# A change to a kernel

A Trainium2 kernel in raw Bass. Each change is traced through the code before it is run; then its result is given, and at the end why.

## The inputs

From the reference program:

~~~python
D_MODEL = 1024
BATCH = 1
SEQ = 256
DEPTH = 2
DEC_BATCH = 8
DEC_SEQ = 4
PAST_LEN = 2048
PAGE_SIZE = 128
N_A_LAYERS = (DEPTH + 1) // 2
N_B_LAYERS = DEPTH // 2
N_VRES = max(N_B_LAYERS - 1, 0)
CHUNK = 128
A_WIDTH = 2 * D_MODEL
A_GROUPS = 8
A_GROUP_DIM = A_WIDTH // A_GROUPS
HEAD_DIM = 64
N_HEADS = D_MODEL // HEAD_DIM
LORA_W = 64
LORA_A = 64
LORA_V = 32
LORA_G = 160
D_FF = 2816
N_EXPERTS = 8
TOP_K = 2
RMS_EPS = 1e-6
LN_EPS = 1e-5
GN_EPS = 64e-5
kernel_name = "gmlp_chunk_rwkv7_hybrid_step"
~~~

The reference program's inputs, by name, type and shape:

~~~text
x_prompt: float32 [1, 256, 1024]
x_sample: float32 [8, 4, 1024]
state_shift: float32 [1, 8, 1024]
state_wkv: float32 [1, 8, 16, 64, 64]
norm_mix_g: float32 [2, 1024]
norm_ffn_g: float32 [2, 1024]
norm_out_g: float32 [1024]
a_w_in: float32 [1, 1024, 4096]
a_b_in: float32 [1, 4096]
a_ln_g: float32 [1, 2048]
a_ln_b: float32 [1, 2048]
a_w_s: float32 [1, 8, 128, 128]
a_b_s: float32 [1, 8, 128]
a_w_out: float32 [1, 2048, 1024]
b_mu: float32 [1, 6, 1024]
b_w_rkv: float32 [1, 3, 1024, 1024]
b_w0: float32 [1, 1024]
b_w1: float32 [1, 1024, 64]
b_w2: float32 [1, 64, 1024]
b_a0: float32 [1, 1024]
b_a1: float32 [1, 1024, 64]
b_a2: float32 [1, 64, 1024]
b_v0: float32 [0, 1024]
b_v1: float32 [0, 1024, 32]
b_v2: float32 [0, 32, 1024]
b_g1: float32 [1, 1024, 160]
b_g2: float32 [1, 160, 1024]
b_k_k: float32 [1, 1024]
b_k_a: float32 [1, 1024]
b_r_k: float32 [1, 16, 64]
b_lnx_g: float32 [1, 1024]
b_lnx_b: float32 [1, 1024]
b_w_out: float32 [1, 1024, 1024]
f_w_gate: float32 [1, 1024, 2816]
f_w_up: float32 [1, 1024, 2816]
f_w_down: float32 [1, 2816, 1024]
m_router: float32 [1, 1024, 8]
m_w_gate: float32 [1, 8, 1024, 2816]
m_w_up: float32 [1, 8, 1024, 2816]
m_w_down: float32 [1, 8, 2816, 1024]
~~~

## The kernel

This version passes the check below. Parts that the changes do not touch are left out, as marked.

~~~python
from contextlib import ExitStack
import concourse.bass as bass
from concourse import mybir
ALU = mybir.AluOpType
ACT = mybir.ActivationFunctionType
AX_X = mybir.AxisListType.X
F32 = mybir.dt.float32
F32R = mybir.dt.float32r
I32 = mybir.dt.int32
U32 = mybir.dt.uint32
P = 128
D, DC = 1024, 8
NP_, NB, NS = 256, 8, 4
SMP = NB * NS
T = NP_ + SMP
TILES = ((0, 128), (128, 128), (256, 32))
AW, AC = 2048, 16
G = 8
FF, FC = 2816, 22
# ... lines 20 to 26 left out
SLOT = 2048
RING = 4
MRING = 8
ARENA = 49328
# ... lines 31 to 34 left out
def trunk_kernel(nc, a, out):
    with ExitStack() as ctx:
        def sb(name, shape, dt=F32):
            return ctx.enter_context(nc.sbuf_tensor(name, shape, dt))
        def sem(name):
            return ctx.enter_context(nc.semaphore(name))
        banks = [ctx.enter_context(nc.psum_tensor(f"bank{i}", [P, 512], F32)) for i in range(8)]
# ... lines 42 to 51 left out
        with nc.sbuf_tensor("arena", [P, ARENA], F32) as arena:
            pass
        with ExitStack() as ff:
            def sbf(name, shape, dt=F32R):
                return ff.enter_context(nc.sbuf_tensor(name, shape, dt))
            fring = sbf("fring", [P, RING, SLOT], F32)
            fhH, fhL = sbf("fhH", [P, FC, T]), sbf("fhL", [P, FC, T])
            sbf("skip_g", [P, 3456], F32)
            fxH, fxL = sbf("fxH", [P, DC, T]), sbf("fxL", [P, DC, T])
            fw = [(sbf(f"fwH{i}", [P, SLOT]), sbf(f"fwL{i}", [P, SLOT])) for i in range(FRING)]
            sgF = sbf("sgF", [P, 4, T], F32)
            hfF = sbf("hfF", [P, 4, T], F32)
        with ExitStack() as first:
            def sba(name, shape, dt=F32R):
                return first.enter_context(nc.sbuf_tensor(name, shape, dt))
            lowW = [sba(f"lowW{i}", [P, SLOT]) for i in range(RING)]
            inH, inL = sba("inH", [P, DC, T]), sba("inL", [P, DC, T])
            inW01 = [sba(f"inW{i}", [P, 1024]) for i in range(2)]
            onesR = sba("onesR", [P, P])
            sba("skip_a", [P, 128], F32)
            vH, vL = sba("vH", [P, AC, T]), sba("vL", [P, AC, T])
            bsH, bsL = sba("bsH", [P, G, T]), sba("bsL", [P, G, T])
            sba("skip_b", [P, 19200], F32)
            inW2 = sba("inW2", [P, 1024])
        with ExitStack() as second:
            def sbb(name, shape, dt=F32R):
                return second.enter_context(nc.sbuf_tensor(name, shape, dt))
            sbb("skip_c", [P, RING * SLOT], F32)
            outW0 = sbb("outW0", [P, SLOT])
            sbb("skip_d", [P, 256], F32)
# ... lines 82 to 87 stand in the diff
        ering = sb("ering", [P, MRING, SLOT])
        wH = sb("wH", [P, HRING, SLOT], F32R)
        wL = sb("wL", [P, HRING, SLOT], F32R)
        with nc.sbuf_tensor("hrow", [P, 4, D], F32) as hrow:
            hrow = hrow[:, 1:4, :]
        hH, hL = [sb(name, [P, FC, CAP], F32R) for name in ("hH", "hL")]
        with nc.sbuf_tensor("ytk", [P, 3, 2, D], F32) as ytk:
            pass
        rows2 = sb("xrow", [P, 2, D])
        xrow = rows2[0:CAP]
        xgH, xgL = [sb(name, [P, DC, 2 * CAP], F32R) for name in ("xgH", "xgL")]
        ytk_rest = sb("ytk_rest", [P, 4 * D - 4 * DC * CAP])
        emem = sb("emem", [P, 1024])
        xtk = sb("xtk", [P, 3, D])
        yS = sb("yS", [P, D])
# ... lines 103 to 108 left out
        def view(off, n, pattern=None, parts=P, mem=None, **kw):
            v = (arena if mem is None else mem)[0:parts, off:off + n]
            return v.rearrange(pattern, **kw) if pattern else v
        def tokens(off, chunks=DC):
            return view(off, chunks * T, "p (c t) -> p c t", c=chunks)
        def slot(i, pattern, parts=P, n=SLOT, off=0, **kw):
            return view(i * SLOT + off, n, pattern, parts=parts, **kw)
        B = [RING * SLOT + DC * T * k for k in range(10)]
        TOK = B[9] + DC * T
        CHN = TOK + 9 * D
# ... lines 119 to 128 left out
        hT = tokens(B[0])
        uT = tokens(B[3], AC)
        vT = tokens(B[5], AC)
        inW = [x.rearrange("p (k n) -> p k n", k=DC) for x in (*inW01, inW2)]
        outW = [x.rearrange("p (k n) -> p k n", k=AC) for x in (outW1, outW0, outW2)]
        lnG = view(B[7], AW)
        lnB = view(B[7] + AW, AW)
        bsB = tokens(B[9])
        vtok = view(TOK, 3 * AW, "p (i n) -> p i n", i=3)
        xtok = view(TOK + 3 * AW, 3 * D, "p (i n) -> p i n", i=3)
        wsT = view(CHN, G * P, "p (g t) -> p g t", g=G)
        wsraw = view(CHN + G * P, G * P, "p (g t) -> p g t", g=G)
        wsS = view(CHN + 2 * G * P, G * SMP, "p (g t) -> p g t", g=G)
        lnst = view(CHN + 2 * G * P + G * SMP, 3 * 4 * 6, "p (i q s) -> p i q s", i=3, q=4)
        lnmv = view(CHN + 2 * G * P + G * SMP + 72, 6, "p (i s) -> p i s", i=3)
        lnrs = view(CHN + 2 * G * P + G * SMP + 78, 6, "p (i s) -> p i s", i=3)
        xstat = view(CHN + 2 * G * P + G * SMP + 84, 9, "p (k i) -> p k i", k=3)
        xnrow = view(TOK, 3 * D, "p (i n) -> p i n", i=3)
        xsq = view(TOK + 3 * D, 3 * D, "p (i n) -> p i n", i=3)
        xxT, m0T, m1T = tokens(B[1]), tokens(B[2]), tokens(B[3])
# ... lines 149 to 155 stand in the diff
        t1T = tokens(B[0])
        rkT = tokens(B[2])
        bonT = tokens(B[3])
        yT = tokens(B[7])
        ysq = view(CHN + 1024, 4 * T, "p (c t) -> p c t", c=4)
        rstd = tokens(B[0])
        KtT, BtT = tokens(B[0]), tokens(B[9])
        tok = view(TOK, 9 * D, "p (m i n) -> p m i n", m=3, i=3)
        Vk, Kk, Bk = tok[:, 0], tok[:, 1], tok[:, 2]
        MS = view(0, RING * SLOT, "p (s i h t) -> p s i h t", s=4, i=2, h=H)
        KL, BL, KA, BA = range(4)
        XT = view(B[0], 2 * D, "p (i h t) -> p i h t", i=2, h=H)
        X = view(B[0] + 2048, D, "p (h t) -> p h t", h=H)
        T1 = view(B[0] + 3072, D, "p (f h t) -> p f h t", f=2, h=8)
        St = view(CHN, 2 * 512, "p (b c i) -> p b c i", b=2, c=DC)
# ... lines 171 to 188 left out
        nat = [view(o, 512, "p (b j) -> p b j", b=NB) for o in
               (B[9], B[9] + 512, B[9] + 1024, B[9] + 1536, CHN + 7680, CHN + 8192, B[0] + 5888, B[0] + 6400)]
        S0 = [view(o + 512 * q, 512, "p (b i) -> p b i", b=NB) for o in (B[6], B[0] + 2304) for q in range(4)]
        KBx = view(B[8], 2048, "p (k x b j) -> p k x b j", parts=2 * SMP, k=2, x=2, b=NB)
# ... lines 193 to 195 left out
        XTq, Xq, T1q = [view(B[0] + 4352 + 512 * k, 512, "p (h t) -> p h t", parts=2 * SMP, h=H) for k in range(3)]
        SB = slice(SMP, 2 * SMP)
        wkvo = view(CHN + 1024 + 4 * T, 512, "p (c j) -> p c j", c=DC)
        h3T = tokens(B[8])
        def eview(off, n, pattern=None, parts=P, **kw):
            return view(off, n, pattern, parts=parts, mem=emem, **kw)
# ... lines 202 to 225 left out
        S = {}
        for name in """const pool_order vec_in x_in wsS_in vec_ready tr_ready xt_ready sq_ready
            norm_sum rms_ready rinv_ready h_ready f_hi f_lo f_xh f_xl bias_lo sq_sum gr_ready ws_tr ws_copied ws_masked z_ready gelu_done
            v_tr v_evac v_aggr std_ready v_rstd v_norm mix_ready mix_done ao_ready ffg_ready ffu_ready
            sg_ready hf_ready fd_ready masks end_tr end_rows shift_out xx_ready mx_ready
            lo1_ready lo1_done lo2_ready lo2_done kvr_ready kvr_done kk_raw kk_sq kn_ready kn_root kk_chain
# ... lines 232 to 239 left out
        landed = [sem(f"landed{i}") for i in range(MRING)]
        W_LO, X_HI, X_LO = 40, AC, DC + AC
        pieces = []
        def piece(loads, sem_name, value):
            pieces.append((loads, sem_name, value))
        w_in = a["a_w_in"][0].rearrange("(k p) n -> p k n", p=P)
        for n in range(16):
            q = (n + 8) % 16
            piece([(lambda s: slot(s, "p (k n) -> p k n", k=DC), w_in[:, :, 256 * q:256 * q + 256])],
                  "z_ready", 2 * n + 2)
        w_ao = a["a_w_out"][0].rearrange("(k p) n -> p k n", p=P)
        for c in range(DC):
            piece([(lambda s: slot(s, "p (k n) -> p k n", k=AC), w_ao[:, :, P * c:P * c + P])],
# ... lines 253 to 255 left out
        for q in range(11):
            for w, name in ((w_g, "ffg_ready"), (w_u, "ffu_ready")):
                piece([(lambda s: fring[:, s, :].rearrange("p (k n) -> p k n", k=DC), w[:, :, 256 * q:256 * q + 256])],
                      "f_lo", W_LO + 2 * q + (name == "ffu_ready") + 1)
        w_d = a["f_w_down"][0].rearrange("(k p) n -> p k n", p=P)
        for c in range(DC):
            for hf in range(2):
                piece([(lambda s: fring[:, s, 0:11 * P].rearrange("p (k n) -> p k n", k=11),
                        w_d[:, 11 * hf:11 * hf + 11, P * c:P * c + P])], "f_lo", W_LO + 22 + 2 * c + hf + 1)
        piece([(lambda s: slot(s, "p (k n) -> p k n", n=DC * P, k=DC)[:, :, 0:LW], a["b_w1"][0].rearrange("(k p) n -> p k n", p=P)),
               (lambda s: slot(s, "p (k n) -> p k n", n=DC * P, k=DC)[:, :, LW:P], a["b_a1"][0].rearrange("(k p) n -> p k n", p=P))],
              "lo1_ready", 1)
        piece([(lambda s: slot(s, "p (k n) -> p k n", n=DC * LG, k=DC), a["b_g1"][0].rearrange("(k p) n -> p k n", p=P))],
              "lo1_ready", 2)
        piece([(lambda s: slot(s, None, parts=LW, n=D), a["b_w2"][0]),
               (lambda s: slot(s, None, n=D, off=D)[LW:P], a["b_a2"][0])], "lo2_ready", 16)
        for m, i in enumerate((1, 2, 0)):
            w = a["b_w_rkv"][0, i].rearrange("(k p) n -> p k n", p=P)
            for q in range(4):
                piece([(lambda s: slot(s, "p (k n) -> p k n", k=DC), w[:, :, 256 * q:256 * q + 256])],
                      "kvr_ready", 8 * m + 2 * q + 2)
        piece([(lambda s: slot(s, None, n=D), a["b_g2"][0, 0:P]),
               (lambda s: slot(s, None, parts=LG - P, n=D, off=D), a["b_g2"][0, P:LG])], "g_ready", DC)
        w = a["b_w_out"][0].rearrange("(k p) n -> p k n", p=P)
        for q in range(4):
            piece([(lambda s: slot(s, "p (k n) -> p k n", k=DC), w[:, :, 256 * q:256 * q + 256])],
                  "wo_ready", 2 * q + 2)
        sums, arrival = [0] * RING, []
        for n, (loads, _, _) in enumerate(pieces):
            sums[n % RING] += 16 * len(loads)
            arrival.append(sums[n % RING])
        dense = sums + [0] * (MRING - RING)
        F_GU, FPIECES = 24, 38
        def f_words(n):
            return SLOT if n < 22 else 11 * P
# ... lines 291 to 383 left out
        def expert_load(sp, rd, g):
# ... lines 385 to 398 left out
            sp.dma_start(dst, src).then_inc(landed[g % MRING], 16)
# ... lines 400 to 411 left out
        def bc(ap, axis, shape):
            return ap.unsqueeze(axis).to_broadcast(shape)
        block = ctx.enter_context(nc.Block())
        @block.sync
        def _(sp):
            sp.dma_start(xtok[:, 0, :], a["x_prompt"][0, 0:128, :]).then_inc(S["x_in"], 16)
            sp.dma_start(xtok[:, 1, :], a["x_prompt"][0, 128:256, :]).then_inc(S["x_in"], 16)
            sp.dma_start(xtok[0:SMP, 2, :], a["x_sample"].rearrange("b t d -> (b t) d")).then_inc(S["x_in"], 16)
            def stream(lo, hi):
                for n in range(lo, hi):
                    if n >= RING:
                        _, name, value = pieces[n - RING]
                        sp.wait_ge(S[name], value)
                    for dst, src in pieces[n][0]:
                        sp.dma_start(dst(n % RING), src).then_inc(landed[n % RING], 16)
# ... lines 427 to 437 stand in the diff
                sp.dma_start(nat[p], a["state_wkv"][0, :, 2 * p:2 * p + 2].rearrange("b h i j -> (h i) b j")) \
                    .then_inc(S["nat_in"], 16)
            for st in steps:
                if st == ("xl", 1, 5):
                    sp.wait_ge(S["t1_ready"], 20)
                    stream(len(pieces) - 5, len(pieces) - 4)
                if st == ("y", 3):
                    sp.wait_ge(S["y_ready"], 4)
                    stream(len(pieces) - 4, len(pieces) - 1)
                if st[0] == "q_st":
                    p = st[1]
                    q_wait(sp, "q_so", p)
                    sp.dma_start(out["wkv_sample"][0, :, 2 * p:2 * p + 2].rearrange("b h i j -> (h i) b j"), nat[p]) \
                        .then_inc(S["q_out"], 16)
            sp.wait_ge(S["end_rows"], 3)
            sp.dma_start(out["wkv_prompt"][0, 0].rearrange("(c h) i j -> (h i) c j", h=2), wkvo).then_inc(S["st_out"], 16)
            stream(len(pieces) - 1, len(pieces))
# ... lines 455 to 496 left out
        def _(pool):
# ... lines 498 to 552 left out
            step(g.tensor_tensor(id64, ident[:, 0:64], ident[:, 64:128], ALU.add))
            bm = bmask[0:SMP]
            step(g.memset(bm, 1.0))
            step(g.affine_select(out=bm, in_=bm, compare_op=ALU.is_ge, fill=0.0, base=0,
                                 pattern=[[-NS, NB]], channel_multiplier=1))
            step(g.affine_select(out=bm, in_=bm, compare_op=ALU.is_ge, fill=0.0, base=NS - 1,
                                 pattern=[[NS, NB]], channel_multiplier=-1))
            step(g.tensor_copy(bmask[SB], bm))
            step(g.memset(segm, 1.0))
            step(g.memset(segm[:, 0:NP_].rearrange("p (n s) -> p n s", s=CH)[:, :, 0:1], 0.0))
            g.memset(segm[:, NP_:T].rearrange("p (n s) -> p n s", s=NS)[:, :, 0:1], 0.0).then_inc(S["masks"], 1)
            norm_add(1, tokens(B[2]))
            norm_add(2, tokens(B[7]))
            pool.wait_ge(landed[WA % RING], arrival[WA])
            mu_wa = vec[:, col["b_mu"] + 24:col["b_mu"] + 40].rearrange("p (i k) -> p k i", i=2)
# ... lines 568 to 573 stand in the diff
            pool.wait_ge(S["rb_ready"], DC)
            g.tensor_copy(XT, bc(id64, 1, [P, 2 * H, 64]).rearrange("p (i h) t -> p i h t", i=2)).then_inc(S["masks"], 1)
            pool.wait_ge(S["masks"], 3)
            g.tensor_copy(XTq[SB], bc(id64[SB, SMP:2 * SMP], 1, [SMP, H, SMP])).then_inc(S["masks"], 1)
            def key_blocks(p):
                kk = Kk[0:2 * SMP, 2, P * p:P * p + P].rearrange("p (x j) -> p x j", x=2)
                g.tensor_tensor(KBx[:, p % 2], bc(kk, 2, [2 * SMP, 2, NB, HD]),
                                bc(bmask.unsqueeze(1), 3, [2 * SMP, 2, NB, HD]), ALU.mult).then_inc(S["q_pool"], 1)
                q_wait(pool, "q_kb", p)
            pool.wait_ge(S["masks"], 4)
            pool.wait_ge(S["bon_ready"], DC)
            for c in range(DC):
                g.tensor_scalar(bonT[:, c, :], bonT[:, c, :], vcol("b_lnx_b", c), None, ALU.add).then_inc(S["gn_add"], 1)
            pool.wait_ge(S["gn_add"], DC)
            pool.wait_ge(S["sc_ready"], 16)
# ... lines 589 to 625 left out
            norm_add(3, tokens(B[9]))
# ... lines 627 to 661 left out
        def _(act):
# ... lines 663 to 679 left out
            def a_raw(n):
                return slot((n // 2) % RING, "p (k n) -> p k n", k=DC)[:, :, P * (n % 2):P * (n % 2) + P]
            def a_w_high(n):
                if n % 2 == 0:
                    act.wait_ge(landed[(n // 2) % RING], arrival[n // 2])
                if n >= 3:
                    act.wait_ge(S["z_ready"], n - 2)
                nc.scalar.activation(inW[n % 3], a_raw(n), ACT.Copy).then_inc(S["f_hi"], 1)
            def o_w_high(c):
                act.wait_ge(landed[c % RING], arrival[16 + c])
# ... lines 690 to 695 left out
                nc.scalar.activation(outW[c % 3], slot(c % RING, "p (k n) -> p k n", k=AC), ACT.Copy) \
                    .then_inc(S["f_hi"], 1)
            nc.scalar.activation(onesR[:, :], ones[:, :], ACT.Copy)
            a_w_high(0)
            a_w_high(1)
            for c in range(DC):
                act.wait_ge(S["tr_ready"], c + 2)
                nc.scalar.activation(inH[:, c, :], banks[c][:, 0:T], ACT.Copy, scale=vcol("norm_mix_g", c)) \
# ... lines 704 to 709 left out
            for g_ in range(32):
# ... lines 711 to 713 left out
                if g_ == 28:
                    act.wait_ge(S["v_norm"], 3)
                    nc.scalar.activation(bsH[:, :, :], bsB, ACT.Copy).then_inc(S["std_ready"], 1)
# ... lines 717 to 727 left out
            def f_w_high(n):
                act.wait_ge(landed[(F_GU + n) % RING], arrival[F_GU + n])
# ... lines 730 to 737 left out
                nc.scalar.activation(fw[n % FRING][0][:, 0:w], fring[:, (F_GU + n) % RING, 0:w], ACT.Copy) \
                    .then_inc(S["f_hi"], 1)
            o_w_high(1)
            for c in range(AC):
# ... lines 742 to 744 left out
                nc.scalar.activation(vH[:, c, :], vP[:, c, :], ACT.Copy).then_inc(S["f_xh"], 1)
            for c in range(DC):
# ... lines 747 to 749 left out
                nc.scalar.activation(fxH[:, c, :], xT[:, c, :], ACT.Copy, scale=vcol("norm_ffn_g", c)) \
                    .then_inc(S["f_xh"], 1)
                norm_square(1, tokens(B[2]), c)
                if c == 5 or c == 6:
                    f_w_high(c - 5)
            for n in range(FPIECES):
                if n + 2 < FPIECES:
                    f_w_high(n + 2)
                if n == 26:
                    nc.scalar.activation(vecrows[:, 0, 0:1], eps[:, 0:1], ACT.Sqrt)
                if n == 0:
                    norm_root(1)
                if n and n % 2 == 0 and n <= 22:
                    for j in range(2):
                        m = n - 2 + j
                        act.wait_ge(S["hf_ready"], m + 1)
                        nc.scalar.activation(fhH[:, m, :], hfF[:, m % 4, :], ACT.Copy).then_inc(S["f_xh"], 1)
                if n % 2 == 1 and n < 22:
                    for j in range(2):
                        m = n - 1 + j
                        act.wait_ge(S["gr_ready"], m + 1)
# ... lines 771 to 776 stand in the diff
                    .then_inc(S["end_rows"], 1)
            act.wait_ge(S["masks"], 1)
# ... lines 779 to 784 stand in the diff
            for n in range(16):
                act.wait_ge(S["lo2_ready"], n + 1)
# ... lines 787 to 796 stand in the diff
                        s_.activation(kkT[:, c, :], QR[:, c, 0, :], ACT.Square).then_inc(S["kk_sq"], 1)
                if n == 12:
                    act.wait_ge(S["kn_root"], DC)
                    s_.activation(kkT, kkT, ACT.Ln).then_inc(S["kn_root"], 1)
                    act.wait_ge(S["kn_root"], DC + 1)
                    s_.activation(kkT, kkT, ACT.Exp, scale=-0.5).then_inc(S["kn_root"], 1)
            act.wait_ge(S["scan_ready"], DC + 1)
            s_.activation(dT, dT, ACT.Exp, scale=-DECAY).then_inc(S["exp_ready"], 1)
            act.wait_ge(S["kk_chain"], DC + 2)
            s_.activation(kkT, t1T, ACT.Exp, scale=-DECAY).then_inc(S["exp_ready"], 1)
            act.wait_ge(S["exp_ready"], 2)
            s_.activation(t1T, t1T, ACT.Exp, scale=DECAY).then_inc(S["exp_ready"], 1)
            for n in range(18):
                act.wait_ge(S["tk_tr"], n + 1)
                m, i, q = n // 6, n % 6 // 2, n % 2
                rows = TILES[i][1]
                dst = Kk[SB, 2] if (m, i) == (1, 2) else tok[0:rows, (0, 2, 1)[m], i]
                s_.activation(dst[:, 512 * q:512 * q + 512], banks[4 + n % 2][0:rows, :], ACT.Copy).then_inc(S["tk_act"], 1)
            for st in steps:
                k = st[0]
                if k == "x0":
                    i = st[1]
                    for f in range(2):
                        act.wait_ge(S["xt_tr"], 2 * i + f + 1)
                        s_.activation(X[:, 8 * f:8 * f + 8, :], banks[1 + 3 * f][:, :].rearrange("p (h t) -> p h t", h=8),
                                      ACT.Copy).then_inc(S["x0_ready"], 1)
                elif k == "t1":
                    _, i, m = st
                    n = 5 * i + m - 1
                    for f in range(2):
                        act.wait_ge(S["t1_ready"], 2 * n + f + 1)
                        s_.activation(T1[:, f], banks[3 * f][:, :].rearrange("p (h t) -> p h t", h=8), ACT.Copy) \
                            .then_inc(S["t1_done"], 1)
                elif k == "w1":
                    c, tb = st[1], 64 * (st[1] % 2)
                    act.wait_ge(S["w1_ready"], c + 1)
                    s_.activation(W1[tb:tb + 64, 0], banks[0][tb:tb + 64, :].rearrange("p (c i) -> p c i", c=DC), ACT.Copy) \
                        .then_inc(S["w1_act"], 1)
                elif k == "u":
                    c, tb = st[1], 64 * (st[1] % 2)
                    act.wait_ge(S["u_ready"], 2 * c + 1)
                    s_.activation(Us[tb:tb + 64, 0], banks[2][tb:tb + 64, :].rearrange("p (c i) -> p c i", c=DC), ACT.Copy) \
                        .then_inc(S["u_act"], 1)
                elif k == "y":
                    c = st[1]
                    act.wait_ge(S["y_ready"], c + 1)
                    s_.activation(yT[:, :, CH * c:CH * c + CH], banks[5][:, :].rearrange("p (c t) -> p c t", c=DC), ACT.Copy) \
                        .then_inc(S["y_done"], 1)
                elif k == "q_x0":
                    g_ = st[1]
                    q_wait(act, "q_x0", g_)
                    s_.activation(Xq[SB, 8 * g_:8 * g_ + 8, :], banks[7][SB, 0:256].rearrange("p (h t) -> p h t", h=8), ACT.Copy) \
                        .then_inc(S["q_act"], 1)
                elif k == "q_t1":
                    g_ = st[1]
                    q_wait(act, "q_t1", g_)
                    s_.activation(T1q[SB, 8 * g_:8 * g_ + 8, :], banks[7][SB, 0:256].rearrange("p (h t) -> p h t", h=8), ACT.Copy) \
                        .then_inc(S["q_act"], 1)
                elif k == "q_s0":
                    p = st[1]
                    q_wait(act, "q_s0", p)
                    s_.activation(S0[p], banks[6][:, :].rearrange("p (b i) -> p b i", b=NB), ACT.Copy) \
                        .then_inc(S["q_act"], 1)
                elif k == "q_qs" and st[1] % 4 == 3:
# ... lines 861 to 863 left out
                    s_.activation(Qs, banks[6][:, 0:256].rearrange("p (q r t) -> p q r t", q=4, r=2), ACT.Copy) \
                        .then_inc(S["q_act"], 1)
                elif k == "q_w1":
                    q_wait(act, "q_w1", st[1])
                    s_.activation(W1q[SB], banks[7][SB, :], ACT.Copy).then_inc(S["q_act"], 1)
                elif k == "q_u":
                    g_ = st[1]
                    q_wait(act, "q_u", g_)
                    s_.activation(Vk[SB, 2, 512 * g_:512 * g_ + 512], banks[7][SB, :], ACT.Copy).then_inc(S["q_act"], 1)
                elif k == "q_st":
                    p = st[1]
                    q_wait(act, "q_st", p)
                    s_.activation(nat[p], banks[6 if p in (0, 1, 2, 4, 6) else 7][:, :].rearrange("p (b j) -> p b j", b=NB),
                                  ACT.Copy).then_inc(S["q_act"], 1)
# ... lines 878 to 888 left out
                elif k == "state":
                    act.wait_ge(S["end_tr"], 3)
                    s_.activation(wkvo, banks[6][:, :].rearrange("p (c j) -> p c j", c=DC), ACT.Copy).then_inc(S["end_rows"], 1)
# ... lines 892 to 897 left out
            norm_act(3, tokens(B[9]))
            for n in range(0, 6, 2):
# ... lines 900 to 902 left out
                s_.activation(hrow[0:rows, i, 512 * q:512 * q + 512], banks[2 + n % 4][0:rows, :], ACT.Copy) \
# ... lines 904 to 907 left out
            def e_w_high(rd, g):
                act.wait_ge(landed[g % MRING], dense[g % MRING] + rd * (16 * ALL // MRING) + 16 * (g // MRING + 1))
                if not (main(rd) and g < HRING):
                    act.wait_ge(S["e_piece"], rd * ALL + (g - HRING + 1))
                s_.activation(wH[:, g % HRING, :], ering[:, g % MRING, :], ACT.Copy).then_inc(S["e_hi"], 1)
            def e_x_high(rd, e):
                for j in range(2):
                    act.wait_ge(S["e_xtr"], rd * 2 * E_ + (2 * e + j + 1))
                    s_.activation(xgH[:, 4 * j:4 * j + 4, CAP * (e % 2):CAP * (e % 2) + CAP],
                                  banks[2 + j][:, 0:4 * CAP].rearrange("p (c s) -> p c s", c=4),
                                  ACT.Copy).then_inc(S["e_xga"], 1)
            def e_result(rd, e):
# ... lines 920 to 922 left out
                s_.activation(yS[0:CAP, 0:512], banks[4][0:CAP, :], ACT.Copy).then_inc(S["e_ya"], 1)
            for n in range(0, 6, 2):
# ... lines 925 to 927 left out
                s_.activation(xtk[0:rows, i, 512 * q:512 * q + 512], banks[4 + n % 4][0:rows, :], ACT.Copy) \
                    .then_inc(S["h_act"], 1)
            def e_round(rd):
# ... lines 931 to 933 left out
                for g in range(ALL):
# ... lines 935 to 944 left out
                    if i in HID_AT:
# ... lines 946 to 948 left out
                        s_.activation(hH[:, 4 * q:4 * q + nb, :], banks[6 + q % 2][:, 0:nb * CAP]
                                      .rearrange("p (j s) -> p j s", j=nb), ACT.Copy).then_inc(S["e_hh"], 1)
                    if i == 27 and e < E_ - 1:
                        e_x_high(rd, e + 1)
                    if main(rd) and e == LAST and i == 10:
                        act.wait_ge(S["last_sx"], 4)
                        s_.activation(SwT, banks[2][0:CAP, 0:T], ACT.Copy).then_inc(S["last_sx"], 1)
# ... lines 956 to 963 left out
            def last_evict():
                act.wait_ge(S["last_sx"], 6)
                s_.activation(yS[0:CAP, 0:512], banks[4][0:CAP, :], ACT.Copy).then_inc(S["e_ya"], 1)
                act.wait_ge(S["e_piece"], ALL)
                s_.activation(yS[0:CAP, 512:1024], banks[5][0:CAP, :], ACT.Copy).then_inc(S["e_yd"], 1)
# ... lines 969 to 980 left out
            with act.Else():
                act.wait_ge(S["last_sx"], 6)
                s_.activation(yS[0:CAP, 0:512], banks[4][0:CAP, :], ACT.Copy).then_inc(S["e_ya"], 1)
                s_.activation(w7[:, 2, 0:1], eps[:, 0:1], ACT.Sqrt)
                for i, (_, n) in enumerate(TILES):
# ... lines 986 to 988 left out
                    if i == 0:
                        act.wait_ge(S["e_piece"], ALL)
                        s_.activation(yS[0:CAP, 512:1024], banks[5][0:CAP, :], ACT.Copy).then_inc(S["e_yd"], 1)
# ... lines 992 to 999 left out
                for i in (1, 2):
# ... lines 1001 to 1003 left out
                    s_.activation(ytk[0:n, i, 0, 0:512], ytk[0:n, i, 0, 0:512], ACT.Copy, scale=ost[0:n, 2, i:i + 1]) \
                        .then_inc(S["h_act"], 1)
        @block.vector
        def _(dve):
# ... lines 1008 to 1029 left out
            def a_w_low(n):
                dve.wait_ge(S["f_hi"], n + 1)
                raw = slot((n // 2) % RING, "p (k n) -> p k n", k=DC)[:, :, P * (n % 2):P * (n % 2) + P]
                low = lowW[(n // 2) % RING].rearrange("p (k n) -> p k n", k=DC)[:, :, P * (n % 2):P * (n % 2) + P]
                v.tensor_tensor(low, raw, inW[n % 3].bitcast(F32), ALU.subtract).then_inc(S["f_lo"], 1)
            def o_w_low(c):
                dve.wait_ge(S["f_hi"], 32 + c + 1)
                raw = slot(c % RING, "p (k n) -> p k n", k=AC)
                low = lowW[c % RING].rearrange("p (k n) -> p k n", k=AC)
                v.tensor_tensor(low, raw, outW[c % 3].bitcast(F32), ALU.subtract).then_inc(S["f_lo"], 1)
# ... lines 1040 to 1045 left out
            def v_scale(i):
                n = TILES[i][1]
                dve.wait_ge(S["rows_in"], 64)
                v.scalar_tensor_tensor(out=vtok[0:n, i, :], in0=vtok[0:n, i, :], scalar=lnmv[0:n, i, 0:1],
                                       in1=lnG[0:n, :], op0=ALU.subtract, op1=ALU.mult).then_inc(S["v_rstd"], 1)
# ... lines 1051 to 1058 left out
            for c in range(DC):
                dve.wait_ge(S["h_ready"], c + 1)
                v.scalar_tensor_tensor(out=inL[:, c, :], in0=banks[c][:, 0:T], scalar=vcol("norm_mix_g", c), in1=inH[:, c, :].bitcast(F32),
                                       op0=ALU.mult, op1=ALU.subtract).then_inc(S["f_xl"], 1)
# ... lines 1063 to 1099 left out
            v.tensor_tensor(bsL[:, :, :], bsB, bsH[:, :, :].bitcast(F32), ALU.subtract).then_inc(S["bias_lo"], 1)
            o_w_low(0)
            dve.wait_ge(S["gelu_done"], 32)
            for c in range(AC + 1):
# ... lines 1104 to 1108 left out
                if c:
                    dve.wait_ge(S["f_xh"], c)
                    v.tensor_tensor(vL[:, c - 1, :], vP[:, c - 1, :], vH[:, c - 1, :].bitcast(F32), ALU.subtract).then_inc(S["f_xl"], 1)
            def f_w_low(n):
                dve.wait_ge(S["f_hi"], W_LO + n + 1)
                w = f_words(n)
                v.tensor_tensor(fw[n % FRING][1][:, 0:w], fring[:, (F_GU + n) % RING, 0:w],
                                fw[n % FRING][0][:, 0:w].bitcast(F32), ALU.subtract).then_inc(S["f_lo"], 1)
            def f_x_low(c):
                dve.wait_ge(S["f_xh"], X_HI + c + 1)
                v.scalar_tensor_tensor(out=fxL[:, c, :], in0=xT[:, c, :], scalar=vcol("norm_ffn_g", c),
                                       in1=fxH[:, c, :].bitcast(F32), op0=ALU.mult, op1=ALU.subtract).then_inc(S["f_xl"], 1)
# ... lines 1121 to 1130 left out
            def f_down(c):
                dve.wait_ge(S["fd_ready"], 2 * c + 2)
                v.tensor_tensor(sgF[:, c % 4, :], banks[c % 4][:, 0:T], rinv[:, :], ALU.mult).then_inc(S["gr_ready"], 1)
                dve.wait_ge(S["gr_ready"], FC + c + 1)
                v.tensor_tensor(xT[:, c, :], sgF[:, c % 4, :], xT[:, c, :], ALU.add).then_inc(S["xt_ready"], 1)
            for n in range(FPIECES):
# ... lines 1137 to 1145 left out
                if n and n % 2 == 0 and n <= 22:
                    for j in range(2):
# ... lines 1148 to 1150 left out
                        if m >= 4:
                            dve.wait_ge(S["f_xl"], X_LO + DC + m - 3)
                        v.tensor_tensor(hfF[:, m % 4, :], banks[2 + j][:, 0:T], sgF[:, m % 4, :], ALU.mult) \
                            .then_inc(S["hf_ready"], 1)
                    for j in range(2):
                        m = n - 2 + j
                        dve.wait_ge(S["f_xh"], X_HI + DC + m + 1)
                        v.tensor_tensor(fhL[:, m, :], hfF[:, m % 4, :], fhH[:, m, :].bitcast(F32), ALU.subtract) \
                            .then_inc(S["f_xl"], 1)
# ... lines 1160 to 1162 left out
                if n + 2 < FPIECES:
# ... lines 1164 to 1167 left out
            hs = hT[:, :, NP_:T].rearrange("p c (b s) -> p c b s", s=NS)
            xs = xxT[:, :, NP_:T].rearrange("p c (b s) -> p c b s", s=NS)
            v.tensor_copy(lastc[:, :, 0:1], hT[:, :, NP_ - 1:NP_]).then_inc(S["xx_ready"], 1)
            v.tensor_copy(lastc[:, :, 1:1 + NB], hs[:, :, :, NS - 1]).then_inc(S["xx_ready"], 1)
            v.tensor_tensor(xxT[:, :, 1:NP_], hT[:, :, 0:NP_ - 1], hT[:, :, 1:NP_], ALU.subtract).then_inc(S["xx_ready"], 1)
            v.tensor_scalar(xxT[:, :, 0:1], hT[:, :, 0:1], -1.0, None, ALU.mult).then_inc(S["xx_ready"], 1)
            v.tensor_tensor(xs[:, :, :, 1:NS], hs[:, :, :, 0:NS - 1], hs[:, :, :, 1:NS], ALU.subtract) \
                .then_inc(S["xx_ready"], 1)
            shift = vec[:, col["state_shift"]:col["state_shift"] + 64].rearrange("p (b c) -> p c b", c=DC)
            v.tensor_tensor(xs[:, :, :, 0], shift, hs[:, :, :, 0], ALU.subtract).then_inc(S["xx_ready"], 1)
            dve.wait_ge(S["xx_ready"], 6)
            free_after = (None, None, ("lo1_ready", 2), ("kvr_ready", 8))
            for n, i in enumerate((5, 1, 2, 0)):
                if free_after[n]:
                    dve.wait_ge(S[free_after[n][0]], free_after[n][1])
# ... lines 1183 to 1188 stand in the diff
            dve.wait_ge(S["lo2_done"], 16)
            dve.wait_ge(S["mx_ready"], 32)
            for c in range(DC):
                v.tensor_scalar(t1T[:, c, :], aT[:, c, :], vcol("b_k_a", c), omka[:, c:c + 1], ALU.mult, ALU.add) \
                    .then_inc(S["kk_chain"], 1)
            dve.wait_ge(S["kk_chain"], DC)
            v.tensor_tensor(kT, kT, t1T, ALU.mult).then_inc(S["kk_chain"], 1)
            dve.wait_ge(S["kk_chain"], DC + 1)
            dve.wait_ge(S["masks"], 1)
            for c in range(DC):
                v.tensor_tensor_scan(out=t1T[:, c, :], data0=segm, data1=dT[:, c, :], initial=0.0,
                                     op0=ALU.mult, op1=ALU.add).then_inc(S["scan_ready"], 1)
            dve.wait_ge(S["scan_ready"], DC)
            v.tensor_tensor(dT, t1T, dT, ALU.subtract).then_inc(S["scan_ready"], 1)
            for c in range(DC):
# ... lines 1204 to 1223 left out
            dve.wait_ge(S["kvr_ready"], 16)
# ... lines 1225 to 1232 left out
            def r_chunks(lo, hi):
                for c in range(lo, hi):
                    dve.wait_ge(S["kvr_ready"], 16 + c + 1)
# ... lines 1236 to 1337 left out
            norm_dve(3, col["norm_ffn_g"] + 8, tokens(B[8]))
# ... lines 1339 to 1344 left out
            for i, (_, n) in enumerate(TILES):
# ... lines 1346 to 1348 left out
                v.tensor_tensor(wts[0:n, i, 0:1], top[0:n, i, 1:2], top[0:n, i, 0:1], ALU.subtract).then_inc(S["r_e"], 1)
# ... lines 1350 to 1377 left out
            def e_w_low(rd, g):
                dve.wait_ge(S["e_hi"], rd * ALL + (g + 1))
                v.tensor_tensor(wL[:, g % HRING, :], ering[:, g % MRING, :], wH[:, g % HRING, :].bitcast(F32),
                                ALU.subtract).then_inc(S["e_lo"], 1)
            def e_x_low(rd, e):
                for j in range(2):
                    dve.wait_ge(S["e_xga"], rd * 2 * E_ + (2 * e + j + 1))
                    o = CAP * (e % 2)
                    v.tensor_tensor(xgL[:, 4 * j:4 * j + 4, o:o + CAP],
                                    banks[2 + j][:, 0:4 * CAP].rearrange("p (c s) -> p c s", c=4),
                                    xgH[:, 4 * j:4 * j + 4, o:o + CAP].bitcast(F32), ALU.subtract).then_inc(S["e_xgd"], 1)
# ... lines 1389 to 1467 left out
            def e_round(rd):
# ... lines 1469 to 1475 left out
                for g in range(ALL):
# ... lines 1477 to 1488 left out
                    if i in HID_AT:
# ... lines 1490 to 1492 left out
                        v.tensor_tensor(hL[:, 4 * q:4 * q + nb, :], banks[6 + q % 2][:, 0:nb * CAP]
                                        .rearrange("p (j s) -> p j s", j=nb), hH[:, 4 * q:4 * q + nb, :].bitcast(F32),
                                        ALU.subtract).then_inc(S["e_hl"], 1)
# ... lines 1496 to 1512 left out
            assert chain[0] == r_first
# ... lines 1514 to 1547 left out
        def _(pe):
# ... lines 1549 to 1559 left out
            n_piece = [0]
            def arrived():
                n = n_piece[0]
                n_piece[0] += 1
                pe.wait_ge(landed[n % RING], arrival[n])
                return n % RING
# ... lines 1566 to 1574 left out
            def f_product(bank, w2, x2, k, start, stop):
                for m, (l, r) in enumerate(((0, 0), (1, 0), (0, 1))):
                    mm = t.matmul(bank[:, 0:T], w2[l], x2[r][:, k, :], start=(start and m == 0), stop=(stop and m == 2))
                return mm
            for n in range(16):
                w = lowW[n % RING].rearrange("p (k n) -> p k n", k=DC)
                n_piece[0] += 1
                for j in range(2):
                    g_ = 2 * n + j
                    pe.wait_ge(S["f_lo"], g_ + 1)
                    if g_ >= 4:
                        pe.wait_ge(S["gelu_done"], g_ - 3)
                    for k in range(DC):
                        if g_ == 0:
                            pe.wait_ge(S["f_xl"], k + 1)
                        mm = f_product(banks[g_ % 4], (inW[g_ % 3][:, k, :], w[:, k, P * j:P * j + P]), (inH, inL), k,
# ... lines 1591 to 1633 left out
            for c in range(DC):
                w = lowW[c % RING].rearrange("p (k n) -> p k n", k=AC)
                n_piece[0] += 1
                pe.wait_ge(S["f_lo"], 32 + c + 1)
                if c >= 4:
                    pe.wait_ge(S["xt_ready"], DC + c - 3)
                for k in range(AC):
                    if c == 0:
                        pe.wait_ge(S["f_xl"], DC + k + 1)
                    mm = f_product(banks[c % 4], (outW[c % 3][:, k, :], w[:, k, :]), (vH, vL), k,
                                   k == 0, k == AC - 1)
                mm.then_inc(S["ao_ready"], 1)
            for n in range(22):
                q, up = n // 2, n % 2
                n_piece[0] += 1
                pe.wait_ge(S["f_lo"], W_LO + n + 1)
                w2 = [x[:, :].rearrange("p (k n) -> p k n", k=DC) for x in fw[n % FRING]]
                for j in range(2):
# ... lines 1652 to 1655 left out
                    for k in range(DC):
                        if n == 0 and j == 0:
                            pe.wait_ge(S["f_xl"], X_LO + k + 1)
                        mm = f_product(banks[2 * up + j], [x[:, k, P * j:P * j + P] for x in w2], (fxH, fxL), k,
                                       k == 0, k == DC - 1)
                    mm.then_inc(S["ffu_ready" if up else "ffg_ready"], 1)
                if n == 0:
                    norm_pe(1, tokens(B[2]))
            for n in range(22, FPIECES):
                c, hf = (n - 22) // 2, n % 2
                n_piece[0] += 1
                if c >= 4:
                    pe.wait_ge(S["xt_ready"], 2 * DC + c - 3)
                elif c == 0 and hf == 0:
                    pe.wait_ge(S["gr_ready"], FC)
                elif c >= 2 and hf == 0:
                    pe.wait_ge(S["hf_ready"], FC)
                pe.wait_ge(S["f_lo"], W_LO + n + 1)
                w2 = [x[:, 0:11 * P].rearrange("p (k n) -> p k n", k=11) for x in fw[n % FRING]]
                for k in range(11):
                    if c == 0:
                        pe.wait_ge(S["f_xl"], X_LO + DC + 11 * hf + k + 1)
                    mm = f_product(banks[c % 4], [x[:, k, :] for x in w2], (fhH, fhL), 11 * hf + k,
                                   hf == 0 and k == 0, hf == 1 and k == 10)
                mm.then_inc(S["fd_ready"], 1)
            norm_pe(2, tokens(B[7]))
            n_piece[0] += 1
            assert n_piece[0] == WA + 1
            pe.wait_ge(landed[WA % RING], arrival[WA])
# ... lines 1685 to 1693 left out
            def project(bank, w, x, ks, inc, first_wait=None):
                for k in range(ks):
                    if first_wait is not None:
                        pe.wait_ge(S["mx_ready"], first_wait + k + 1)
# ... lines 1698 to 1705 left out
            s_ = arrived()
            g1v = slot(s_, "p (k n) -> p k n", n=DC * LG, k=DC)
            project(banks[2][:, 0:T], lambda k: g1v[:, k, 0:P], m0T, DC, None, 0)
            project(banks[3][0:LG - P, 0:T], lambda k: g1v[:, k, P:LG], m0T, DC, "lo1_ready", 0)
            s_ = arrived()
            w2v = (slot(s_, None, parts=LW, n=D), slot(s_, None, n=D, off=D)[LW:P])
# ... lines 1712 to 1728 left out
                    .then_inc(S["rb_ready"], 1)
            def to_tokens(m):
                if m == 0:
                    pe.wait_ge(S["kvr_done"], 16)
                    pe.wait_ge(S["kn_root"], DC)
                else:
                    pe.wait_ge(S["scaled"], (4, 7)[m - 1])
                src = (vfT, BtT, KtT)[m]
                for n in range(6 * m, 6 * m + 6):
                    i, q = n % 6 // 2, n % 2
                    if n >= 2:
                        pe.wait_ge(S["tk_act"], n - 1)
                    t0, rows = TILES[i]
                    for j in range(4):
                        mm = t.transpose(banks[4 + n % 2][0:rows, P * j:P * j + P], src[:, 4 * q + j, t0:t0 + rows],
# ... lines 1744 to 1756 stand in the diff
                    for c in range(DC):
                        pe.wait_ge(S["kk_sq"], c + 1)
                        if c < 4:
                            pe.wait_ge(S["lo2_done"], 13 + c)
                        else:
                            pe.wait_ge(S["kn_root"], c - 3)
                        t.matmul(banks[4 + c % 4][:, 0:T], halves[:, :], kkT[:, c, :], start=True, stop=True) \
                            .then_inc(S["kn_ready"], 1)
                if 18 <= n < 22:
                    to_tokens(n // 2 - 9)
                if n == 20:
                    bonus(0)
                    bonus(1)
            to_tokens(2)
            for c in range(2, DC):
# ... lines 1772 to 1785 left out
            for st in steps:
# ... lines 1787 to 2060 left out
                elif k == "gate":
                    c = st[1]
                    if c == 0:
                        s_ = arrived()
                        g2v = (slot(s_, None, n=D), slot(s_, None, parts=LG - P, n=D, off=D))
# ... lines 2066 to 2073 left out
                elif k == "wo":
                    k_ = st[1]
                    if k_ == 0:
                        wo = [slot(arrived(), "p (k n) -> p k n", k=DC) for q in range(2)]
# ... lines 2078 to 2086 left out
            for q in range(2, 4):
                w = slot(arrived(), "p (k n) -> p k n", k=DC)
# ... lines 2089 to 2095 left out
            norm_pe(3, tokens(B[9]))
# ... lines 2097 to 2188 left out
            def e_round(rd):
# ... lines 2190 to 2192 left out
                for g in range(ALL):
# ... lines 2194 to 2213 left out
                    else:
                        r = i - 22
                        pe.wait_ge(S["e_hl"], rd * 6 * E_ + (6 * e + r // 2 + 1))
                        if main(rd) and e == LAST and i >= 31:
# ... lines 2218 to 2220 left out
                            continue
# ... lines 2222 to 2248 left out
def kernel(**inputs):
# ... lines 2250 to 2254 left out
    for name, value in inputs.items():
        value = np.ascontiguousarray(value)
        if value.size == 0:
            continue
        arrays[name] = value
        a[name] = nc.dram_tensor(name, value.shape, mybir.dt.from_np(value.dtype), kind="ExternalInput").ap()
    out = {name: nc.dram_tensor("out_" + name, shape, F32, kind="ExternalOutput").ap() for name, shape in OUTS.items()}
# ... lines 2262 to 2264 left out
~~~

## The check

Each version is built for the chip and then run in the instruction-level simulator with its race detector on. The run must end, and the outputs must be finite and agree with the reference within bounds. A version can fail by a data race, a semaphore race, a deadlock, NaN or inf, wrong values, a read of memory that it has not written, or a refusal by the build. The simulator fills memory that was never written with NaN and refuses most reads of bytes that still belong to an earlier tile. The race detector takes semaphore waits and drains, with what follows from them, as order. Queue order serves between TensorE's matmuls and transposes, except in the row-tile case below; on another engine it does not order a compute instruction's write after an earlier compute instruction's read, whatever the distance. It also counts as data races, when nothing orders them, two engines on one PSUM bank and 32-partition quadrant, reads included; two matmuls from different row tiles of one tiling mode into one bank and quadrant; and two Pool instructions in which different Q7 cores both read or both write the same 16 partitions, the cores being counted from each operand's start partition. A wait on an engine's compute instruction covers its earlier compute instructions. Most reads of SBUF or PSUM bytes last written under another tensor's name are refused, padding included.

## Change 1, to the kernel above

~~~diff
--- before.py
+++ after.py
@@ -82,6 +82,15 @@
             outW2 = sbb("outW2", [P, SLOT])
             sbb("skip_e", [P, 25216], F32)
             outW1 = sbb("outW1", [P, SLOT])
+        with ExitStack() as fourth:
+            def sbk(name, shape, dt=F32R):
+                return fourth.enter_context(nc.sbuf_tensor(name, shape, dt))
+            sbk("skip_h", [P, 12800], F32)
+            kxL0, kxL1 = sbk("kxL0", [P, DC, T]), sbk("kxL1", [P, DC, T])
+            kxH1 = sbk("kxH1", [P, DC, T])
+            sbk("skip_i", [P, 11520], F32)
+            kwH = [sbk(f"kwH{i}", [P, SLOT]) for i in range(3)]
+            kxH0 = sbk("kxH0", [P, DC, T])
         with ExitStack() as third:
             third.enter_context(nc.sbuf_tensor("skip_f", [P, 19712], F32))
             vP = third.enter_context(nc.sbuf_tensor("vP", [P, AC, T], F32))
@@ -149,7 +158,8 @@
         mixbuf = (m0T, m1T)
         QR = view(B[4], 2 * DC * T, "p (c r t) -> p c r t", c=DC, r=2)
         kT, vfT, aT, dT = tokens(B[6]), tokens(B[7]), tokens(B[8]), tokens(B[9])
-        WA = 62
+        WA, KV = 62, 65
+        assert (B[2], B[4], TOK) == (12800, 17408, 31232)
         wa = slot(WA % RING, "p (k n) -> p k n", n=DC * P, k=DC)
         wa_mu = view(B[8], DC * P, "p (k n) -> p k n", k=DC)
         kkT = tokens(B[1])
@@ -427,11 +437,11 @@
             stream(0, 24)
             sp.wait_ge(S["v_norm"], 3)
             sp.dma_start(out["chunk_v"].rearrange("a b t n -> (a b t) n"), vtok[0:SMP, 2, :]).then_inc(S["chunkv_out"], 16)
-            stream(24, 65)
+            stream(24, 66)
             sp.wait_ge(S["end_rows"], 2)
             sp.dma_start(out["shift_prompt"].rearrange("a b d -> (a b) d"), shrow[0:1, :]).then_inc(S["shift_out"], 16)
             sp.dma_start(out["shift_sample"].rearrange("a b d -> (a b) d"), shrow[1:1 + NB, :]).then_inc(S["shift_out"], 16)
-            stream(65, len(pieces) - 5)
+            stream(66, len(pieces) - 5)
             sp.wait_ge(S["tk_act"], 18)
             sp.wait_ge(S["rb_ready"], DC)
             for p in range(DC):
@@ -568,6 +578,10 @@
             pool.wait_ge(S["ffu_ready"], FC)
             g.tensor_tensor(wa_mu.rearrange("p k (i n) -> p k i n", i=2), wa.rearrange("p k (i n) -> p k i n", i=2),
                             bc(mu_wa, 3, [P, DC, 2, LW]), ALU.mult).then_inc(S["masks"], 1)
+            for q in range(8):
+                pool.wait_ge(S["f_hi"], W_LO + FPIECES + q + 1)
+                g.tensor_tensor(lowW[(KV + q) % RING][:, :], slot((KV + q) % RING, None), kwH[q % 3][:, :].bitcast(F32),
+                                ALU.subtract).then_inc(S["f_lo"], 1)
             pool.wait_ge(S["shift_out"], 32)
             pool.wait_ge(S["tk_act"], 18)
             pool.wait_ge(S["r_done"], DC)
@@ -771,6 +785,12 @@
                         nc.scalar.activation(sgF[:, m % 4, :], sgF[:, m % 4, :], ACT.Silu).then_inc(S["sg_ready"], 1)
             norm_act(2, tokens(B[7]))
             s_ = nc.scalar
+            def k_w_high(q):
+                act.wait_ge(landed[(KV + q) % RING], arrival[KV + q])
+                if q >= 3:
+                    act.wait_ge(S["kvr_ready"], 2 * q - 4)
+                s_.activation(kwH[q % 3][:, :], slot((KV + q) % RING, None), ACT.Copy).then_inc(S["f_hi"], 1)
+            k_w_high(0)
             for hf in range(2):
                 act.wait_ge(S["end_tr"], hf + 1)
                 s_.activation(shrow[:, 512 * hf:512 * hf + 512], banks[4 + hf][0:1 + NB, :], ACT.Copy) \
@@ -779,6 +799,9 @@
             act.wait_ge(S["lo1_ready"], 1)
             s_.activation(lw1, banks[0][0:LW, 0:T], ACT.Tanh).then_inc(S["lo1_done"], 1)
             s_.activation(la1, banks[0][LW:P, 0:T], ACT.Copy).then_inc(S["lo1_done"], 1)
+            act.wait_ge(S["mx_ready"], 2 * DC)
+            s_.activation(kxH1[:, :, :], m1T, ACT.Copy).then_inc(S["f_xh"], 1)
+            k_w_high(1)
             act.wait_ge(S["lo1_ready"], 2)
             s_.activation(lg1[:, 0, :], banks[2][:, 0:T], ACT.Sigmoid).then_inc(S["lo1_done"], 1)
             s_.activation(lg1[0:LG - P, 1, :], banks[3][0:LG - P, 0:T], ACT.Sigmoid).then_inc(S["lo1_done"], 1)
@@ -787,10 +810,16 @@
                 dst, name = (dT, "b_w0") if n < 8 else (aT, "b_a0")
                 s_.activation(dst[:, n % 8, :], banks[4 + n % 4][:, 0:T], ACT.Sigmoid, bias=vcol(name, n % 8)) \
                     .then_inc(S["lo2_done"], 1)
+            k_w_high(2)
             for n in range(16):
                 act.wait_ge(S["kvr_ready"], n + 1)
                 dst = (kT[:, n % 8, :], vfT[:, n % 8, :])[n // 8]
                 s_.activation(dst, banks[n % 4][:, 0:T], ACT.Copy).then_inc(S["kvr_done"], 1)
+                if n % 2 == 1 and n < 11:
+                    k_w_high(n // 2 + 3)
+                if n == 2:
+                    act.wait_ge(S["mx_ready"], 3 * DC)
+                    s_.activation(kxH0[:, :, :], m0T, ACT.Copy).then_inc(S["f_xh"], 1)
                 if n == 8:
                     for c in range(DC):
                         act.wait_ge(S["kk_raw"], c + 1)
@@ -1183,6 +1212,10 @@
                 for c in range(DC):
                     v.scalar_tensor_tensor(out=mixbuf[n % 2][:, c, :], in0=xxT[:, c, :], scalar=vcol("b_mu", 8 * i + c),
                                            in1=hT[:, c, :], op0=ALU.mult, op1=ALU.add).then_inc(S["mx_ready"], 1)
+                if n in (1, 2):
+                    dve.wait_ge(S["f_xh"], X_HI + DC + FC + n)
+                    v.tensor_tensor((kxL1, kxL0)[n - 1][:, :, :], mixbuf[n % 2], (kxH1, kxH0)[n - 1][:, :, :].bitcast(F32), ALU.subtract) \
+                        .then_inc(S["f_xl"], 1)
             dve.wait_ge(S["kvr_done"], DC)
             for c in range(DC):
                 v.tensor_scalar(QR[:, c, 0, :], kT[:, c, :], vcol("b_k_k", c), None, ALU.mult).then_inc(S["kk_raw"], 1)
@@ -1744,13 +1777,28 @@
                                          ident[:, :])
                     mm.then_inc(S["tk_tr"], 1)
             for n in range(0, 24, 2):
-                w = slot(arrived(), "p (k n) -> p k n", k=DC)
+                if n < 16:
+                    q = n // 2
+                    assert n_piece[0] == KV + q
+                    n_piece[0] += 1
+                    pe.wait_ge(S["f_lo"], W_LO + FPIECES + q + 1)
+                    if n % 8 == 0:
+                        pe.wait_ge(S["f_xl"], X_LO + DC + FC + n // 8 + 1)
+                    kw = [x.rearrange("p (k n) -> p k n", k=DC) for x in (kwH[q % 3], lowW[(KV + q) % RING])]
+                else:
+                    w = slot(arrived(), "p (k n) -> p k n", k=DC)
                 for j in range(2):
                     if n >= 20:
                         pe.wait_ge(S["r_done"], n + j - 19)
                     elif n >= 4:
                         pe.wait_ge(S["kvr_done"], n + j - 3)
                     m = n // 8
+                    if n < 16:
+                        for k in range(DC):
+                            mm = f_product(banks[(n + j) % 4], [x[:, k, P * j:P * j + P] for x in kw],
+                                           ((kxH1, kxL1), (kxH0, kxL0))[m], k, k == 0, k == DC - 1)
+                        mm.then_inc(S["kvr_ready"], 1)
+                        continue
                     project(banks[(n + j) % 4][:, 0:T], lambda k: w[:, k, P * j:P * j + P], (m1T, m0T, m1T)[m], DC,
                             "kvr_ready", 8 + 8 * m)
                 if n == 10:
~~~

### Trace

1. Hunks in order.
 - New stack `fourth` over the arena: `kxL0`, `kxL1`, `kxH1`, `kwH[0..2]`, `kxH0`.
 - `KV = 65` and a layout assert.
 - SP: piece 65 is streamed before the `end_rows` wait.
 - Pool: eight subtractions into `lowW`, waiting on `f_hi`, incrementing `f_lo`.
 - Act: `k_w_high` at eight places (`f_hi`), copies into `kxH1` and `kxH0` (`f_xh`).
 - DVE: two subtractions into `kxL1`, `kxL0` (`f_xl`).
 - PE: K and V projections become three-term f32r products from `kwH`, `lowW`, `kx*`.

2. Addresses, in words. DC*T = 2304, B[k] = 8192 + 2304k. `skip_h` ends at 12800 = B[2].
 - `kxL0` 12800–15104 is `m0T`; `kxL1` 15104–17408 is `m1T`; `kxH1` 17408–19712 is B[4], the first half of `QR`.
 - `skip_i` ends at 31232 = TOK. `kwH` fills 31232–37376, `kxH0` 37376–39680, below CHN = 40448.
 - `lowW[i]` begins `first`, so it lies exactly on slot i; the Pool subtraction is in place, as `a_w_low` already is.
 - The total is inside ARENA, so no space is added.

3. Piece numbers: 16 + 8 + 22 + 16 = 62 is WA, 63 is g1, 64 is lo2, and 65–76 are the twelve rkv pieces in order K, V, R. On PE, `n_piece` is 63 after WA and two `arrived()` calls make it 65, so `assert n_piece[0] == KV + q` holds at q = 0 and, by one per trip, through q = 7. At n = 16 `arrived()` takes 73, the first R piece. There are 82 pieces, so `len(pieces) - 5` is 77 and `stream(66, 77)` is consistent.

4. Semaphore bases.
 - `f_hi`: 32 + 8 + 38 = 78 = W_LO + FPIECES; new values 79–86.
 - `f_lo`: the same 78; Pool gives 79–86.
 - `f_xh`: 16 + 8 + 22 = 46 = X_HI + DC + FC; DVE waits 47 and 48.
 - `f_xl`: 8 + 16 + 8 + 22 = 54 = X_LO + DC + FC; PE waits 55 at n = 0 and 56 at n = 8.

 All agree.

5. Can two engines' increments of `f_lo` mix? Pool's first follows `f_hi` ≥ 79, given by `k_w_high(0)` after `landed` of piece 65, which SP issued after `pieces[61]`, that is `f_lo` ≥ 78. Every DVE increment therefore precedes Pool's first. No ambiguous wait arises.

6. Does `k_w_high(0)`, placed before the `end_rows` copies, lock with SP? SP waits for `end_rows` ≥ 2, which Act gives after `k_w_high(0)`. Piece 65 is now in `stream(24, 66)`, before that wait, and needs only `f_lo` 78. The moved boundary closes it.
 - Piece 66 (slot 2) needs `lo1_ready` 1 and `end_rows` 2; `k_w_high(1)` comes after both.
 - Piece 67 needs `lo1_ready` 2; `k_w_high(2)` stands after the lo2 evictions.
 - Piece 68 needs `lo2_ready` 16; `k_w_high(3)` is at n = 1 of the eviction loop.

7. Eviction loop by hand. `if n % 2 == 1 and n < 11` gives n = 1, 3, 5, 7, 9 and q = 3..7. Each waits `kvr_ready` 2q-4 = 2, 4, 6, 8, 10, which is n + 1, already met. It means PE has finished piece q-3, the previous user of `kwH[q % 3]`, and PE's `f_lo` wait puts Pool's read of it earlier. Loads: piece 69 needs `kvr_ready` 2, piece 72 needs 8; both come earlier. PE at n = 6 needs `f_lo` 82 (q = 3) and `kvr_done` 3, both reachable. At n = 14 it needs q = 7, issued at Act n = 9, after n = 8's `kk_raw` waits. `kk_raw` needs `kvr_done` 8 and the fourth mix (`kvr_ready` 8), both met. PE's norm block at n = 10 needs `kk_sq`, given at Act n = 8. There is no cycle.

8. Mixes. DVE n = 1 writes `m1T`, bringing `mx_ready` to 16. Act waits 2*DC = 16, copies `kxH1`; DVE waits `f_xh` 47 and subtracts in place, so its own writes to `m1T` are ordered through Act. DVE n = 2 waits `lo1_ready` 2, writes `m0T` (24); Act, at n = 2 of the evictions, waits 24 and copies `kxH0`; DVE waits 48. Could DVE be held too long? PE's first eight products need only `f_xl` 55, so Act reaches n = 2. DVE n = 3 rewrites `m1T` over `kxL1` after `kvr_ready` 8, when PE has finished K and, through `f_xl` 55, DVE's own read is covered. The R projection then reads `m1T` under the arena's name after `mx_ready` 24 + k + 1.

9. Who used the new bytes before? `kwH` and `kxH0` lie over the FFN's `fw` area, `kxH1` over `fhL`. Act writes them after `norm_act(2)`, whose squares depend on the final `xT`; DVE's `f_down(7)` waits `fd_ready` 16, the last PE product. The waits inside `norm_act` are left out, as is FRING. Some small views (`lw1`, `lg1`, `lastc`, `shrow`) are also in omitted lines; if one lay in TOK it would be overwritten. `lg1` is presumably read by the later gate product, and Act fills `tok` with no visible wait for `shift_out`, so neither `lg1` nor `shrow` is likely there; `lastc` and `lw1` stay unseen.

10. Who uses them after?
 - `QR` over `kxH1` is written after `kvr_done` 8, past the last K product.
 - `rkT` and `bonT` rewrite B[2] and B[3], in a part of the kernel that follows R.
 - `tok` over `kwH` and `kxH0` is written after `tk_tr`, whose first transposes wait `kvr_done` 16.
 - Slots: pieces 73–76 write all 2048 words of slots 1, 2, 3, 0 under the arena's name, so nothing later finds `lowW` bytes there.

11. Pool hazards. Each operand starts at partition 0 with 128 partitions, so each core stays on its own rows; the Trainium skill ("GPSIMD Engine Reference") gives core k partitions 16k..16k+15. Slot reuse at q + 4 passes `f_lo`, PE, `kvr_ready`, SP, `landed`, Act and `f_hi`, which orders the write after Pool's earlier read. Its operands are all SBUF. Writing f32r from Pool rather than DVE: the Trainium skill does not say it is illegal; rounding of so small a term would not show. Pool's later work (`XT`, `bonT`) is after `tk_act` 18, so the loop delays nothing needed.

12. PSUM. PE at n = 0..3 has no `kvr_done` wait and writes banks 0–3, where `lw1`, `la1`, `lg1` were evicted. Act's lo2 evictions stand after those reads. PE's waits on `lo2_done` before the fifth lo2 product are in omitted lines; with four banks for sixteen products such a wait must exist. From n = 4 `kvr_done` n + j - 3 frees the bank. Start is on k = 0, m = 0 only and stop on k = 7, m = 2, one group per bank at a time. The pairs (wH,xH), (wL,xH), (wH,xL) match `f_product`, with `kx1` for K (mix i = 1) and `kx0` for V (i = 2), in the order of the weights.

13. Weighing. No printed line yields a fault. The riskiest new access is Act's rewriting of `kwH[q % 3]`, closed by `act.wait_ge(S["kvr_ready"], 2 * q - 4)`; the likeliest deadlock is closed by `stream(24, 66)`. The remaining risk is an unseen view in the TOK region. The forecast is a pass.

Verdict before the run: it passes the check (chance of passing: 80 in 100).

### Result

The version passed the check. It also gave the right result on a Trainium2 chip.

## Why change 1 passed

A near version deadlocked:

~~~text
DeadlockException: Deadlock detected!
simulate(): machine quiescent with 28 timeline(s) still parked — deadlock:
  core 0 I-13473: parked on SemWait { wait: SyncWait { sync_type: semaphore, id: 141, ant_name: Some("end_rows"), wait_mode: sem_ge_imm, wait_value: Some(2), wait_reg: None }, receive_overhead_ns: 12 }
  core 0 I-186: parked on SemWait { wait: SyncWait { sync_type: semaphore, id: 141, ant_name: Some("end_rows"), wait_mode: sem_ge_imm, wait_value: Some(2), wait_reg: None }, receive_overhead_ns: 0 }
[cut]
~~~

From that version to this one:

~~~diff
--- before.py
+++ after.py
@@ -438,9 +438,9 @@
             sp.wait_ge(S["v_norm"], 3)
             sp.dma_start(out["chunk_v"].rearrange("a b t n -> (a b t) n"), vtok[0:SMP, 2, :]).then_inc(S["chunkv_out"], 16)
-            stream(24, 65)
+            stream(24, 66)
             sp.wait_ge(S["end_rows"], 2)
             sp.dma_start(out["shift_prompt"].rearrange("a b d -> (a b) d"), shrow[0:1, :]).then_inc(S["shift_out"], 16)
             sp.dma_start(out["shift_sample"].rearrange("a b d -> (a b) d"), shrow[1:1 + NB, :]).then_inc(S["shift_out"], 16)
-            stream(65, len(pieces) - 5)
+            stream(66, len(pieces) - 5)
             sp.wait_ge(S["tk_act"], 18)
             sp.wait_ge(S["rb_ready"], DC)
~~~

The easiest place to break is Act's first new wait. `k_w_high(0)` stands before the two `end_rows` copies and waits for `landed[(KV + q) % RING]` to reach `arrival[KV + q]`. With `KV = 65` that is piece 65, in slot 1.

SP issues that piece in program order. `stream(24, 66)` puts it ahead of `sp.wait_ge(S["end_rows"], 2)`, and it needs only `pieces[61]`, which is `f_lo` 78, all from DVE's subtractions on earlier weights. So the load lands, Act passes on to the copies, and SP then gets its count.

The near version had `stream(24, 65)`, which covers pieces 24 to 64. SP then waited for `end_rows` 2 before issuing piece 65, while Act waited for piece 65 before giving `end_rows`. The message shows I-13473 and I-186 parked on `end_rows` at 2. One of them is likely SP's wait; Act's parked wait is not in the part printed. The boundary is the only thing that differs.

The later pieces do not repeat the cycle: piece 66 needs `lo1_ready` 1, and `k_w_high(1)` comes after both copies. The rule comes from the code and the message: a queue that waits cannot issue the load behind that wait.

The trace in hindsight. The forecast was right. Step 6 decided it: it put the question about `end_rows` and closed it with the moved boundary, which is the very fault of the near version. The piece numbers, semaphore bases, addresses and eviction-loop counts recompute as written.

Step 1 is false in "at eight places": four calls are written, and with the one in the loop run five times they make eight calls. Step 10's claim that `rkT` and `bonT` are written in a part that follows R is not shown by the printed lines: `bonus(0)` stands at n = 20, inside the R loop, and the first writes are left out; what `kxL0` and `kxL1` need is only that the V and K products are done.

Step 9 rested on left-out lines for FRING, the waits in `norm_act` and the place of the small views. Step 12 guessed that an unseen `lo2_done` wait "must exist". The pass settles these for the simulator's checks, and the chip run gave the right result. It also settles step 11's doubt over Pool writing f32r.

To carry over. When a new wait for a streamed load is put ahead of increments that the loading queue itself waits for, check that the load is issued before that queue's wait, counting the piece index against the bounds of the stream call.
